# A change to a kernel

A Trainium2 kernel in raw Bass. Each change is traced through the code before it is run; then its result is given, and at the end why.

## The inputs

From the reference program:

~~~python
D_MODEL = 1024
BATCH = 1
SEQ = 256
DEPTH = 1
HEAD_DIM = 64
N_HEADS_MOBA = 8
N_HEADS_SB = 8
D_MOBA = N_HEADS_MOBA * HEAD_DIM
D_SB = N_HEADS_SB * HEAD_DIM
MOBA_BLOCK = 256
MOBA_TOP_K = 3
Q_CHUNK = 128
ROPE_THETA = 500000.0
ROPE_DIM = HEAD_DIM // 4
D_FF = 2816
FFN_RES = 0.5
EPS = 1e-6
D_IN = 3 * D_MOBA + 3 * D_SB + 2 * D_MODEL
NEG = -1e30
N_HEADS_FOX = 8
N_HEADS_DSA = 8
N_IDX_HEADS = 8
IDX_DIM = 64
TOPK_MAX = 256
Q_BLOCK = 128
N_BUCKETS = 32
MAX_DISTANCE = 128
NEG_INF = -1e30
FOX_W = N_HEADS_FOX * HEAD_DIM
DSA_W = N_HEADS_DSA * HEAD_DIM
IDX_Q_W = N_IDX_HEADS * IDX_DIM
IN_SPLITS = (FOX_W, FOX_W, FOX_W, N_HEADS_FOX,
             DSA_W, HEAD_DIM, HEAD_DIM,
             IDX_Q_W, IDX_DIM, N_IDX_HEADS,
             D_MODEL, D_MODEL)
IN_WIDTH = 3 * FOX_W + N_HEADS_FOX + DSA_W + 2 * HEAD_DIM + IDX_Q_W + IDX_DIM + N_IDX_HEADS + 2 * D_MODEL
_drawn_inputs = setup_inputs
def setup_inputs(seed=0):
    out = dict(first_inputs(seed))
    for name, value in second_inputs(seed + 1).items():
        if name != "x":
            out[name + "_2"] = value
    return out
def setup_inputs(seed=0):
    import zlib
    import numpy as np
    out = dict(_drawn_inputs(seed))
    spreads = {}
    factors = {'b_gate': 8.0,
     'ffn1_norm_2': 4.404,
     'mix_norm_2': 3.404,
     'b_forget_2': 41.151,
     'fox_q_norm_2': 8.0,
     'fox_k_norm_2': 8.0,
     'dsa_q_norm_2': 8.0,
     'dsa_k_norm_2': 8.0,
     'ffn2_norm_2': 7.235,
     'rel_bias_2': 3.108}
    for name, (base, spread) in spreads.items():
        noise = np.random.default_rng([zlib.crc32(name.encode()), seed]).standard_normal(out[name].shape)
        drawn = base * np.exp(spread * noise) if base else spread * noise
        out[name] = __import__('jax').numpy.asarray(drawn.astype(out[name].dtype))
    for name, factor in factors.items():
        out[name] = (out[name] * factor).astype(out[name].dtype)
    return out
~~~

## The kernel

This version passes the check below. Parts that the changes do not touch are left out, as marked.

~~~python
from contextlib import ExitStack
import concourse.bass as bass
from concourse import mybir
F32 = mybir.dt.float32
F32R = mybir.dt.float32r
I32 = mybir.dt.int32
ALU = mybir.AluOpType
ACT = mybir.ActivationFunctionType
AX_X = mybir.AxisListType.X
P = 128
SEQ = 256
DM = 1024
FF = 2816
HD = 64
NH = 8
HW = NH * HD
KC = DM // P
TT = SEQ // P
NB = 512
CH = 256
NCH = FF // CH
EPS = 1e-6
NEG = -1e30
TOPK = min(256, SEQ // 4)
SC = 384
SLOTS = 4
# ... lines 27 to 31 left out
BASE = {}
# ... lines 33 to 35 left out
    BASE[_ph] = _n
# ... lines 37 to 40 left out
PREP_OF = {"F0": 0, "M0": 1, "F1": 2, "F2": 3, "M1": 4, "F3": 5}
NARROW = BASE["M1"] + 2
NW = 208
# ... lines 44 to 50 left out
PHASES = ("F0", "M0", "F1", "F2", "M1", "F3")
STEPS = [(ph, i, us) for ph in PHASES for i, us in enumerate(steps_of(ph))]
def next_units(phase, i):
    n = next(k for k, s in enumerate(STEPS) if s[:2] == (phase, i)) + 1
    return STEPS[n][2] if n < len(STEPS) else []
# ... lines 56 to 82 left out
        for slot, kind, what in items_of(b):
# ... lines 84 to 112 left out
LAST_SLOT = 48
INV_FREQ = [500000.0 ** (-k * 2.0 / 16) for k in range(8)]
C_ID, C_CAUSAL, C_PAST, C_GE, C_ONE, C_LE, C_END = 0, 128, 512, 896, 1024, 1152, 1280
def build(nc, a, out):
    ctx = ExitStack()
    with ctx:
        def sb(name, shape, dt=F32):
            return ctx.enter_context(nc.sbuf_tensor(name, shape, dt))
        def sem(name):
            return ctx.enter_context(nc.semaphore(name))
        bank = [ctx.enter_context(nc.psum_tensor(f"bank{i}", [P, NB], F32)) for i in range(8)]
# ... lines 124 to 127 left out
        xg = sb("xg", [P, TT, DM])
        xT_hi = sb("xT_hi", [P, KC, SEQ], F32R)
        xT_lo = sb("xT_lo", [P, KC, SEQ], F32R)
        gain = [sb(f"gain{i}", [P, DM]) for i in range(2)]
        gate = sb("gate", [P, TT, 2 * DM])
        const = sb("const", [P, C_END])
# ... lines 134 to 139 left out
        def mb(name, shape, dt=F32):
            return mix.enter_context(nc.sbuf_tensor(name, shape, dt))
# ... lines 142 to 151 left out
        with late:
            kT_b = late.enter_context(nc.sbuf_tensor("kT_b", [P, HW // P, SEQ], F32))
# ... lines 154 to 158 left out
        index, work = gate[:, 1, DM:DM + SC], gate[:, 0, DM:DM + SC]
# ... lines 160 to 167 left out
        ss = cols(14)
        rstd = cols(14)
        nv, ny, nt = cols(16), cols(16), cols(16)
# ... lines 171 to 176 left out
        lgt = cols(16)
        m8 = cols(16)
        ngt = cols(2)
        freq = cols(8)
        cosr = cols(16)
        sinr = cols(16)
        posf = cols(2)
        bfor = cols(8)
        posi = sb("posi", [P, 2], I32)
        nyi = sb("nyi", [P, 16], I32)
# ... lines 187 to 199 stand in the diff
        x_turned = sem("x_turned")
        xT_hi_done = sem("xT_hi_done")
        xT_lo_done = sem("xT_lo_done")
        squared = sem("squared")
        rstd_done = sem("rstd_done")
# ... lines 205 to 234 left out
        mT_lo = sem("mT_lo")
        logf = sem("logf")
        lnf = sem("lnf")
        vrow_mm = sem("vrow_mm")
        vrow_sb = sem("vrow_sb")
        vrow_out = sem("vrow_out")
        table_in = sem("table_in")
        b_row_in = [sem("b_row_in0"), sem("b_row_in1")]
        pos_in = sem("pos_in")
        freq_set = sem("freq_set")
        ang_done = sem("ang_done")
        sin_done = sem("sin_done")
# ... lines 247 to 250 left out
        ident = const[:, C_ID:C_ID + P]
# ... lines 252 to 256 left out
        bias_rows = nc.dram_tensor("bias_rows", [NH, P, SC], F32).ap()
# ... lines 258 to 264 left out
        gains = ["ffn1_norm", "mix_norm", "ffn2_norm", "final_norm",
                 "ffn1_norm_2", "mix_norm_2", "ffn2_norm_2"]
# ... lines 267 to 275 stand in the diff
            return bank[2 + 2 * tt + n] if ph[0] == "F" else bank[2 * n + tt]
        def wait_quarter(eng, ph, q):
            if ph[0] == "F":
                if q < 3:
                    eng.wait_ge(tile_done, TILES[ph] + NCH + q + 1)
                else:
                    eng.wait_ge(unit_used, BASE[ph] + FFN_UNITS)
            elif q % 2 == 0:
                eng.wait_ge(tile_done, TILES[ph] + PROJ + 4 + q // 2 + 1)
            else:
                eng.wait_ge(unit_used, BASE[ph] + MIX_UNITS - 2 + 2 * (q // 2))
        def wait_chunk(eng, ph, j, tt):
            if tt == 0:
                eng.wait_ge(tile_done, TILES[ph] + j + 1)
            else:
                eng.wait_ge(unit_used, BASE[ph] + 2 * j + 2)
        def head_bank(it):
            return bank[6 + it.m % 2]
# ... lines 294 to 301 stand in the diff
            def put(u, dst, src):
                sp.dma_start(dst, src).then_inc(raw_in[u % SLOTS], 16)
            def load_gate_up(f, c, hf, u, i=0, k=0):
                free(u, i, k)
                slot = raw[u % SLOTS][:].rearrange("p (k n) -> p k n", k=4)
# ... lines 307 to 309 left out
            def load_rows(w, u, r0, rows, c0, width):
                free(u)
                slot = raw[u % SLOTS][:, 0:rows * width].rearrange("p (k n) -> p k n", k=rows)
# ... lines 313 to 316 left out
            def load_narrow(u, hf):
                free(u)
                slot = raw[u % SLOTS][:, 0:4 * NW].rearrange("p (k n) -> p k n", k=4)
# ... lines 320 to 323 left out
            for ph in PHASES:
                u0 = BASE[ph]
                if ph[0] == "F":
# ... lines 327 to 332 stand in the diff
                        load_gate_up(f, 1, 1, u0 + 3)
                        load_gate_up(f, 2, 0, u0 + 4)
                        load_gate_up(f, 2, 1, u0 + 5)
                        first = 3
                    else:
                        first = 1
# ... lines 339 to 359 left out
            for q, (tt, n) in enumerate(Q_FFN):
                sp.wait_ge(gained, 4 * 7 + q + 1)
                sp.dma_start(out[0, tt * P:(tt + 1) * P, n * NB:(n + 1) * NB],
                             x[:, tt, n * NB:(n + 1) * NB]).then_inc(stored, 16)
# ... lines 364 to 391 stand in the diff
                            pool.wait_ge(evac_dve, 2 * (g - 1))
                        pool.dma_start(b_row[g % 2][:], a["b_gate"][g * NB:(g + 1) * NB].partition_broadcast(P))\
                            .then_inc(b_row_in[g % 2], 16)
# ... lines 395 to 400 stand in the diff
                            pool.dma_start(hg[r * HD:(r + 1) * HD, k:k + 1],
                                           a[name].rearrange("(d o) -> d o", o=1)).then_inc(mix_in, 16)
                    pool.dma_start(bfor, a["b_forget_2"].partition_broadcast(P)).then_inc(mix_in, 16)
        MIX_IN = 16 * 10
        @block.scalar
        def _(act):
            chain = [0]
            def link(ins):
                chain[0] += 1
                ins.then_inc(act_chain, 1)
                act.wait_ge(act_chain, chain[0])
            def split_hi(u, i=0, k=0):
                n = 4 * NW if u in (NARROW, NARROW + 1) else UNIT
                act.wait_ge(raw_in[u % SLOTS], landed(u) + 16 * DMAS * (k // SLOTS) * i)
# ... lines 415 to 433 stand in the diff
                        act.wait_ge(tile_done, TILES[ph] + c + 2 * i + 1)
                    else:
                        act.wait_ge(unit_used, BASE[ph] + 2 * c + 2 + 4 * i)
                    g = GAIN_OF[ph]
                    act.activation(gsil[tt], bank[2 * (c % 2) + tt][:, 0:CH], ACT.Silu,
                                   scale=rstd[:, 2 * g + tt:2 * g + tt + 1]).then_inc(silu_done, 1)
            def hidden_hi(ph, c, i=0):
                act.wait_ge(h_turned, NCH * FFN_OF[ph] + c + 2 * i + 1)
                act.activation(hT_hi[:, bass.ds(2 * c + 4 * i, 2), :],
# ... lines 443 to 451 stand in the diff
                        silu(ph, j, i)
                        split_hi(u0 + 4 + 2 * j, i, 4)
                        hidden_hi(ph, j, i)
                        split_hi(u0 + 5 + 2 * j, i, 4)
                for s in range(NCH, NCH + 6):
# ... lines 457 to 459 left out
                    for u in us[:1]:
                        split_hi(u)
                    if s == NCH:
# ... lines 463 to 472 stand in the diff
                    def mv(dst, src, last=False):
                        ins = act.activation(dst, src, ACT.Copy, scale=r(tt))
                        if last:
                            ins.then_inc(evac_act, 1)
                    if j == 0:
                        act.wait_ge(rstd_done, g + 1)
                    for tt in range(TT):
                        src = bank[2 * (j % 2) + tt]
# ... lines 481 to 561 left out
                for slot in range(LAST_SLOT):
# ... lines 563 to 591 left out
                    if slot == 42:
                        act.wait_ge(gated if b == 1 else evac_dve, 8)
                        for br in range(2):
                            act.activation(gate[:, :, br * DM:(br + 1) * DM], gate[:, :, br * DM:(br + 1) * DM],
                                           ACT.Sigmoid).then_inc(sigmoid, 1)
                for u in next_units(ph, 12)[:]:
                    split_hi(u)
                for q, (tt, n) in enumerate(Q_MIX):
                    act.wait_ge(m_turned, 4 * b + q + 1)
                    act.activation(xT_hi[:, 4 * n:4 * n + 4, tt * P:(tt + 1) * P],
# ... lines 602 to 622 stand in the diff
        @block.vector
        def _(dve):
            chain = [0]
            def link(ins):
                chain[0] += 1
                ins.then_inc(dve_chain, 1)
                dve.wait_ge(dve_chain, chain[0])
            def split_lo(u, i=0, k=0):
                n = 4 * NW if u in (NARROW, NARROW + 1) else UNIT
                dve.wait_ge(hi_done, u + k * i + 1)
# ... lines 633 to 676 stand in the diff
                    dve.wait_ge(silu_done, 2 * NCH * FFN_OF[ph] + 2 * c + tt + 1 + 4 * i)
                    dve.scalar_tensor_tensor(hs[c % 2][tt], bank[2 * (c % 2) + tt][:, CH:2 * CH],
                                             rstd[:, 2 * g + tt:2 * g + tt + 1], gsil[tt],
                                             ALU.mult, ALU.mult).then_inc(h_done, 1)
            def hidden_lo(ph, c, i=0):
                dve.wait_ge(hT_hi_done, NCH * FFN_OF[ph] + c + 2 * i + 1)
                k = bass.ds(2 * c + 4 * i, 2)
                dve.tensor_tensor(hT_lo[:, k, :], bank[6 + c % 2][:].rearrange("p (k t) -> p k t", k=2),
# ... lines 685 to 693 stand in the diff
                        split_lo(u0 + 4 + 2 * j, i, 4)
                        hidden_lo(ph, j, i)
                        split_lo(u0 + 5 + 2 * j, i, 4)
                for s in range(NCH, NCH + 6):
# ... lines 698 to 700 left out
                    for u in us[:1]:
                        split_lo(u)
                    if s == NCH:
# ... lines 704 to 709 stand in the diff
                v = hss[:, 0:TT * n].rearrange("p (t h) -> p t h", t=TT)
                link(dve.tensor_reduce(v, tmp.rearrange("p t (h d) -> p t h d", d=HD), AX_X, ALU.add))
                link(rsqrt(hss[:, 0:TT * n], hss[:, 0:TT * n], TT * n, 1.0 / HD))
                for tt in range(TT):
                    ins = dve.tensor_tensor(dst[:, tt, :].rearrange("p (h d) -> p h d", d=HD),
                                            src[:, tt, :].rearrange("p (h d) -> p h d", d=HD),
                                            hss[:, tt * n:(tt + 1) * n].rearrange("p (h o) -> p h o", o=1)
                                            .to_broadcast([P, n, HD]), ALU.mult)
                return ins
# ... lines 719 to 725 stand in the diff
                    v = xg[:].rearrange("p t (h d) -> p t h d", d=HD)
                    tmp = y[1][:].rearrange("p t (k h d) -> p t k h d", k=4, d=8)
                    for tt in range(TT):
# ... lines 729 to 737 left out
                        dve.tensor_tensor(x2, t[2], t[3], ALU.add).then_inc(rows_ready, 1)
# ... lines 739 to 831 left out
                def top_round(k):
                    for tt, c in ((0, slice(0, P)), (1, slice(P, SC))):
                        src = index if k == 0 else work
# ... lines 835 to 853 left out
                def y_turned(it):
                    br, tt = it.what
                    dve.wait_ge(y_hi, 4 * b + 2 * br + tt + 1)
                    t = slice(tt * P, (tt + 1) * P)
# ... lines 858 to 865 stand in the diff
                            dve.wait_ge(unit_used, BASE[ph] + 20 + 2 * br + n + 1)
                        if q == 0:
                            dve.wait_ge(sigmoid, 2 * b + br + 1)
                        c = slice(n * NB, (n + 1) * NB)
                        gt = gate[:, tt, br * DM + n * NB:br * DM + (n + 1) * NB]
                        dst = xg[:, tt, c] if br == 0 else gt
                        ins = dve.tensor_tensor(dst, gt, bank[2 * n + tt][:], ALU.mult)
                        if br == 1:
                            link(ins)
                            ins = dve.tensor_tensor(xg[:, tt, c], xg[:, tt, c], gt, ALU.add)
                        ins.then_inc(merged, 1)
                rounds = {21 + k: k for k in range(TOPK // 8)}
                for slot in range(LAST_SLOT):
# ... lines 879 to 914 left out
                    if q in (0, 2):
                        for u in next_units(ph, j)[q // 2:q // 2 + 1]:
                            split_lo(u)
                    if slot == 45:
# ... lines 919 to 974 stand in the diff
                wait_quarter(dve, "F3", q)
                dve.scalar_tensor_tensor(x[:, tt, c], acc_bank("F3", tt, n)[:], 0.5, x[:, tt, c],
                                         ALU.mult, ALU.add).then_inc(gained, 1)
        @block.tensor
        def _(pe):
# ... lines 980 to 986 left out
            def four(u, tt, dst, k0, first, last, n=NB):
                for k4 in range(4):
                    mh, ml = rows(u, n, k4, 0, n)
# ... lines 990 to 1013 stand in the diff
                    for k in range(2):
                        ins = pe.transpose(bank[6 + c % 2][:, k * SEQ + tt * P:k * SEQ + (tt + 1) * P],
# ... lines 1016 to 1024 stand in the diff
                        turn_hidden(ph, j, i)
                        chunk(ph, 1 + j, 1, i)
                for d in range(NCH):
                    u = BASE[ph] + 2 * NCH + d
# ... lines 1029 to 1034 stand in the diff
                                      hT_hi, hT_lo, mh, ml, d == 0 and k == 0, d == NCH - 1 and k == 1)
                        if d == NCH - 1 and q < 3:
                            m.then_inc(tile_done, 1)
# ... lines 1038 to 1047 stand in the diff
                        pe.wait_ge(read_sem(was), was.read)
                    return bank[4 + it.i % 2]
# ... lines 1050 to 1124 left out
                def head(it):
# ... lines 1126 to 1135 left out
                    pe.matmul(O[:, HD:P], w[:, SEQ:SC], v[:, 1, :], start=False, stop=True).then_inc(head_out, 1)
                def y_turn(it):
                    br, tt = it.what
                    last = max(t.m for t in HEADS if t.b == b and (t.what[0] in ("moba", "fox")) == (br == 0))
                    pe.wait_ge(head_read, last + 1)
                    S = score_bank(it)
# ... lines 1142 to 1149 stand in the diff
                    if j == 0:
                        pe.wait_ge(xT_lo_done, 4 * PREP_OF[ph] + quarters(ph).index((tt, hf)) + 1)
                    if j >= 2 and hf == 0 and tt == 0:
                        if j - 2 < 6:
                            pe.wait_ge(evac_act, 12 * b + 2 * (j - 1))
                        elif b == 0:
                            pe.wait_ge(evac_dve, 2 * (j - 7))
                        else:
                            pe.wait_ge(gated, 2 * (j - 7))
                    m = four(u, tt, bank[2 * (j % 2) + tt][:, 0:n], 4 * hf, hf == 0, hf == 1, n)
                    if tt == 1:
                        m.then_inc(unit_used, 1)
                    elif hf == 1:
                        m.then_inc(tile_done, 1)
                def branch(br, q):
                    n, tt = divmod(q, 2)
                    u = u0 + 20 + 2 * br + n
                    pe.wait_ge(lo_done, u + 1)
                    ty = [t for t in ITEMS[b] if t.kind == "TY" and t.what == (br, tt)][0]
                    pe.wait_ge(read_d, ty.read)
                    if br == 0:
                        pe.wait_ge(gated if b else evac_dve, 8)
                    else:
# ... lines 1173 to 1182 stand in the diff
                        d = slot - it.slot
                        if (it.kind == "SM" and d == SM_AT["out"]) or (it.kind == "SB" and d == SB_AT["out"]):
# ... lines 1185 to 1190 left out
                            turn(it)
                        if it.kind in ("SM", "SB", "IX") and d == 0:
# ... lines 1193 to 1223 stand in the diff
                else:
                    mixer(int(ph[1]))
# ... lines 1226 to 1232 left out
def constants():
# ... lines 1234 to 1243 left out
    onehot = (np.arange(32)[:, None] == bucket[None, :]).astype(np.float32)
# ... lines 1245 to 1251 left out
    consts, onehot = constants()
# ... lines 1253 to 1263 left out
~~~

## The check

Each version is built for the chip and then run in the instruction-level simulator with its race detector on. The run must end, and the outputs must be finite and agree with the reference within bounds. A version can fail by a data race, a semaphore race, a deadlock, NaN or inf, wrong values, a read of memory that it has not written, or a refusal by the build. The simulator fills memory that was never written with NaN and refuses most reads of bytes that still belong to an earlier tile. The race detector takes semaphore waits and drains, with what follows from them, as order. Queue order serves between TensorE's matmuls and transposes, except in the row-tile case below; on another engine it does not order a compute instruction's write after an earlier compute instruction's read, whatever the distance. It also counts as data races, when nothing orders them, two engines on one PSUM bank and 32-partition quadrant, reads included; two matmuls from different row tiles of one tiling mode into one bank and quadrant; and two Pool instructions in which different Q7 cores both read or both write the same 16 partitions, the cores being counted from each operand's start partition. A wait on an engine's compute instruction covers its earlier compute instructions. Most reads of SBUF or PSUM bytes last written under another tensor's name are refused, padding included.

## Change 1, to the kernel above

~~~diff
--- before.py
+++ after.py
@@ -187,13 +187,16 @@
         ki = sb("ki", [P, 16], I32)
         hs = [[gate[:, 1, DM + (2 * i + t) * CH:DM + (2 * i + t + 1) * CH] for t in range(TT)] for i in range(2)]
         gsil = [gate[:, 0, DM + t * CH:DM + (t + 1) * CH] for t in range(TT)]
-        onehot = gate[:, 1, 0:SC]
+        onehot = gate[0:32, 1, 0:SC]
+        gain_zf = gate[:, 1, 0:DM]
+        lag_rows = gate[0:NH, 1, SC:2 * SC]
         raw_in = [sem(f"raw_in{i}") for i in range(SLOTS)]
         hi_done = sem("hi_done")
         lo_done = sem("lo_done")
         unit_used = sem("unit_used")
         tile_done = sem("tile_done")
-        x_in = sem("x_in")
+        x_in = [sem("x_in0"), sem("x_in1")]
+        ident_in = sem("ident_in")
         const_in = sem("const_in")
         gain_in = sem("gain_in")
         gained = sem("gained")
@@ -267,9 +270,11 @@
         GAIN_OF = {"F0": 0, "M0": 1, "F1": 2, "Z": 3, "F2": 4, "M1": 5, "F3": 6}
         Q_FFN = [(0, 0), (0, 1), (1, 0), (1, 1)]
         Q_MIX = [(0, 0), (1, 0), (0, 1), (1, 1)]
-        PREV = {"M0": "F0", "F1": "M0", "F2": "F1", "M1": "F2", "F3": "M1"}
+        PREV = dict(zip(PHASES[1:], PHASES))
+        NEXT = dict(zip(PHASES, PHASES[1:]))
+        EARLY = {"M0": 1, "F1": 2, "F2": 1, "M1": 1, "F3": 2}
         def quarters(ph):
-            return Q_MIX if ph in ("F1", "F3") else Q_FFN
+            return Q_MIX if ph in ("F0", "F1", "F3") else Q_FFN
         def turn_banks(ph):
             return [4, 5, 6, 7] if ph in ("F0", "F1", "F3") else [0, 1, 6, 7]
         def acc_bank(ph, tt, n):
@@ -294,8 +299,10 @@
         block = ctx.enter_context(nc.Block())
         @block.sync
         def _(sp):
-            sp.dma_start(x[:, 0, :], a["x"][0, 0:P, :]).then_inc(x_in, 16)
-            sp.dma_start(x[:, 1, :], a["x"][0, P:SEQ, :]).then_inc(x_in, 16)
+            def load_x(n):
+                c = slice(n * NB, (n + 1) * NB)
+                for tt in range(TT):
+                    sp.dma_start(x[:, tt, c], a["x"][0, tt * P:(tt + 1) * P, c]).then_inc(x_in[n], 16)
             def free(u, i=0, k=0):
                 if u >= SLOTS:
                     sp.wait_ge(lo_done, u + k * i - SLOTS + 1)
@@ -327,6 +334,8 @@
                     f = FFN_OF[ph]
                     for c in range(1):
                         for hf in range(2):
+                            if ph == "F0":
+                                load_x(hf)
                             load_gate_up(f, c, hf, u0 + 2 * c + hf)
                     if ph == "F0":
                         load_gate_up(f, 1, 0, u0 + 2)
@@ -364,28 +373,24 @@
             sp.wait_ge(stored, 16 * 4)
         @block.gpsimd
         def _(pool):
-            pool.dma_start(gain[0][:], a[gains[0]].partition_broadcast(P)).then_inc(gain_in, 16)
-            pool.dma_start(const[:], a["consts"]).then_inc(const_in, 16)
-            pool.dma_start(onehot[0:32, :], a["onehot"]).then_inc(table_in, 16)
-            pool.dma_start(lgt[0:32, 0:NH], a["rel_bias_2"]).then_inc(table_in, 16)
+            pool.dma_start(const[:, P:], a["consts"][:, P:]).then_inc(const_in, 16)
             for t in range(TT):
                 pool.dma_start(posi[:, t:t + 1], a["positions"][0, t * P:(t + 1) * P]
                                .rearrange("(p o) -> p o", o=1)).then_inc(pos_in, 16)
             for k in range(8):
                 m = nc.gpsimd.memset(freq[:, k:k + 1], INV_FREQ[k])
             m.then_inc(freq_set, 1)
-            for g in range(2):
-                pool.wait_ge(vrow_sb, 4 * g + 4)
-                src = gate[:, 0, 0:4 * SC] if g == 0 else gate[:, 1, SC:5 * SC]
-                pool.dma_start(bias_rows[4 * g:4 * g + 4].rearrange("h p c -> p h c"),
-                               src.rearrange("p (h c) -> p h c", h=4)).then_inc(vrow_out, 16)
-            pool.wait_ge(vrow_out, 32)
+            pool.dma_start(onehot, a["onehot"]).then_inc(table_in, 16)
+            pool.dma_start(lgt[0:32, 0:NH], a["rel_bias_2"]).then_inc(table_in, 16)
             for m in range(1, 7):
-                pool.wait_ge(gain_in, 16 * m)
                 if m >= 2:
-                    pool.wait_ge(gained, 4 * (m - 1))
+                    pool.wait_ge(gain_in, 16 * (m - 1))
+                    pool.wait_ge(gained, 4 * (5 if m == 5 else m - 1))
                 pool.dma_start(gain[m % 2][:], a[gains[m]].partition_broadcast(P)).then_inc(gain_in, 16)
                 if m == 1:
+                    pool.wait_ge(vrow_sb, 1)
+                    pool.dma_start(bias_rows, lag_rows.rearrange("h (o c) -> h o c", o=1).to_broadcast([NH, P, SC]))\
+                        .then_inc(vrow_out, 16)
                     pool.wait_ge(unit_used, BASE["F0"] + FFN_UNITS)
                     for g in range(4):
                         if g >= 2:
@@ -395,6 +400,7 @@
                 if m == 5:
                     pool.wait_ge(unit_used, BASE["F2"] + FFN_UNITS)
                     skew = bass.AP(bias_rows.tensor, P - 1, [[SC - 1, P], [P * SC, NH], [1, SEQ]])
+                    pool.wait_ge(vrow_out, 16)
                     pool.dma_start(toep[:], skew).then_inc(mix_in, 16)
                     for k, name in enumerate(("fox_q_norm_2", "fox_k_norm_2", "dsa_q_norm_2", "dsa_k_norm_2")):
                         for r in range(2):
@@ -415,19 +421,29 @@
                 if u >= SLOTS:
                     act.wait_ge(unit_used, u + k * i - SLOTS + 1)
                 act.activation(w_hi[u % SLOTS][:, 0:n], raw[u % SLOTS][:, 0:n], ACT.Copy).then_inc(hi_done, 1)
-            def prep(ph):
-                p = PREP_OF[ph]
-                for q, (tt, n) in enumerate(quarters(ph)):
-                    act.wait_ge(x_turned, 4 * p + q + 1)
+            def turned_hi(ph, qs):
+                for q in qs:
+                    tt, n = quarters(ph)[q]
+                    act.wait_ge(x_turned, 4 * PREP_OF[ph] + q + 1)
                     act.activation(xT_hi[:, 4 * n:4 * n + 4, tt * P:(tt + 1) * P],
                                    bank[turn_banks(ph)[q]][:].rearrange("p (k t) -> p k t", k=4),
                                    ACT.Copy).then_inc(xT_hi_done, 1)
-                square(GAIN_OF[ph])
-            def square(g):
+            def square(g, after):
                 for tt in range(TT):
-                    act.wait_ge(gained, 4 * (g + 1) if g != 3 else 13)
-                    act.activation(gate[:, tt, 0:DM], x[:, tt, :], ACT.Square,
+                    act.wait_ge(gained, after[tt])
+                    if 2 * g + tt > 0:
+                        act.wait_ge(squared, 2 * g + tt)
+                    act.activation(gate[:, 0, 0:DM], x[:, tt, :], ACT.Square,
                                    accum_out=ss[:, 2 * g + tt:2 * g + tt + 1]).then_inc(squared, 1)
+            def squares(ph):
+                g = GAIN_OF[ph]
+                if ph == "F2":
+                    square(3, (14, 16))
+                    square(4, (18, 20))
+                elif quarters(ph) == Q_MIX:
+                    square(g, (4 * g + 3, 4 * g + 4))
+                else:
+                    square(g, (4 * g + 2, 4 * g + 4))
             def silu(ph, c, i=0):
                 for tt in range(TT):
                     if tt == 0:
@@ -443,9 +459,16 @@
                                bank[6 + c % 2][:].rearrange("p (k t) -> p k t", k=2), ACT.Copy).then_inc(hT_hi_done, 1)
             def ffn(ph):
                 u0 = BASE[ph]
-                prep(ph)
-                for u in next_units(ph, 0):
-                    split_hi(u)
+                if ph == "F0":
+                    split_hi(u0)
+                    turned_hi(ph, (0, 1))
+                    split_hi(u0 + 1)
+                    turned_hi(ph, (2, 3))
+                else:
+                    turned_hi(ph, range(4))
+                split_hi(u0 + 2)
+                squares(ph)
+                split_hi(u0 + 3)
                 act.wait_ge(rstd_done, GAIN_OF[ph] + 1)
                 with act.Fori(0, (NCH - 1) // 2) as i:
                     for j in range(2):
@@ -463,10 +486,18 @@
                         hidden_hi(ph, NCH - 1)
                     for u in us[1:]:
                         split_hi(u)
+                    if ph == "F0" and s == NCH + 1:
+                        act.wait_ge(vrow_mm, 1)
+                        act.activation(lag_rows, bank[1][0:NH, 0:SC], ACT.Copy).then_inc(vrow_sb, 1)
+                    if ph == "F0" and s == NCH + 2:
+                        act.wait_ge(ang_done, 1)
+                        act.activation(sinr, sinr, ACT.Sin).then_inc(sin_done, 1)
+                        act.activation(cosr, cosr, ACT.Sin).then_inc(sin_done, 1)
             def mixer(b):
                 ph = ("M0", "M1")[b]
                 g = GAIN_OF[ph]
-                prep(ph)
+                turned_hi(ph, range(4))
+                squares(ph)
                 def r(tt):
                     return rstd[:, 2 * g + tt:2 * g + tt + 1]
                 def evac(j):
@@ -602,21 +633,12 @@
                                    bank[4 + q][:].rearrange("p (k t) -> p k t", k=4), ACT.Copy).then_inc(mT_hi, 1)
                 for u in next_units(ph, 13):
                     split_hi(u)
-            for g in range(2):
-                for h in range(4):
-                    act.wait_ge(vrow_mm, 4 * g + h + 1)
-                    dst = gate[:, 0, h * SC:(h + 1) * SC] if g == 0 else gate[:, 1, (h + 1) * SC:(h + 2) * SC]
-                    act.activation(dst, bank[h][:, 0:SC], ACT.Copy).then_inc(vrow_sb, 1)
-            act.wait_ge(ang_done, 1)
-            act.activation(sinr, sinr, ACT.Sin).then_inc(sin_done, 1)
-            act.activation(cosr, cosr, ACT.Sin).then_inc(sin_done, 1)
-            for u in STEPS[0][2]:
-                split_hi(u)
-            act.wait_ge(vrow_out, 32)
+            act.dma_start(gain[0][:, 0:NB], a[gains[0]][0:NB].partition_broadcast(P)).then_inc(x_in[0], 16)
+            act.dma_start(ident, a["consts"][:, 0:P]).then_inc(ident_in, 16)
+            act.dma_start(gain[0][:, NB:], a[gains[0]][NB:].partition_broadcast(P)).then_inc(x_in[1], 16)
             ffn("F0")
             mixer(0)
             ffn("F1")
-            square(3)
             ffn("F2")
             mixer(1)
             ffn("F3")
@@ -633,44 +655,78 @@
                 s = u % SLOTS
                 dve.tensor_tensor(w_lo[s][:, 0:n], raw[s][:, 0:n], w_hi[s][:, 0:n], ALU.subtract).then_inc(lo_done, 1)
             def rsqrt(dst, src, n, mean):
-                link(dve.tensor_scalar(nv[:, 0:n], src, mean, EPS, ALU.mult, ALU.add))
-                link(dve.tensor_scalar(nyi[:, 0:n], nv[:, 0:n].bitcast(I32), 1, None, ALU.logical_shift_right))
-                link(dve.tensor_scalar(nyi[:, 0:n], nyi[:, 0:n], -1.0, float(0x5F3759DF), ALU.mult, ALU.add))
-                y0 = nyi[:, 0:n].bitcast(F32)
-                for k in range(4):
-                    y1 = dst if k == 3 else ny[:, 0:n]
-                    link(dve.tensor_tensor(nt[:, 0:n], y0, y0, ALU.mult))
-                    link(dve.tensor_tensor(nt[:, 0:n], nt[:, 0:n], nv[:, 0:n], ALU.mult))
-                    link(dve.tensor_scalar(nt[:, 0:n], nt[:, 0:n], -0.5, 1.5, ALU.mult, ALU.add))
-                    ins = dve.tensor_tensor(y1, y0, nt[:, 0:n], ALU.mult)
-                    if k < 3:
+                v, t, y0 = nv[:, 0:n], nt[:, 0:n], nyi[:, 0:n]
+                link(dve.tensor_scalar(v, src, mean, EPS, ALU.mult, ALU.add))
+                link(dve.tensor_scalar(y0, v.bitcast(I32), 1, None, ALU.logical_shift_right))
+                dve.tensor_scalar(v, v, -0.5, None, ALU.mult)
+                link(dve.tensor_scalar(y0, y0, -1.0, float(0x5F3759DF), ALU.mult, ALU.add))
+                y0 = y0.bitcast(F32)
+                for k in range(3):
+                    y1 = dst if k == 2 else ny[:, 0:n]
+                    link(dve.tensor_tensor(t, y0, y0, ALU.mult))
+                    link(dve.tensor_tensor(t, t, v, ALU.mult))
+                    ins = dve.scalar_tensor_tensor(y1, t, 1.5, y0, ALU.add, ALU.mult)
+                    if k < 2:
                         link(ins)
                     y0 = y1
                 return ins
-            def residual(ph, scale):
+            def residual(ph, q):
                 prev = PREV.get(ph)
+                g = 3 if ph == "F2" else GAIN_OF[ph]
+                tt, n = quarters(ph)[q]
+                c = slice(n * NB, (n + 1) * NB)
+                if prev:
+                    wait_quarter(dve, prev, q)
+                    link(dve.scalar_tensor_tensor(x[:, tt, c], acc_bank(prev, tt, n)[:],
+                                                  1.0 if prev[0] == "M" else 0.5, x[:, tt, c], ALU.mult, ALU.add))
+                w = gain_zf if ph == "F2" else gain[g % 2][:]
+                dve.tensor_tensor(xg[:, tt, c], x[:, tt, c], w[:, c], ALU.mult).then_inc(gained, 1)
+            def turned_lo(ph, q):
+                tt, n = quarters(ph)[q]
+                dve.wait_ge(xT_hi_done, 4 * PREP_OF[ph] + q + 1)
+                t = slice(tt * P, (tt + 1) * P)
+                dve.tensor_tensor(xT_lo[:, 4 * n:4 * n + 4, t],
+                                  bank[turn_banks(ph)[q]][:].rearrange("p (k t) -> p k t", k=4),
+                                  xT_hi[:, 4 * n:4 * n + 4, t], ALU.subtract).then_inc(xT_lo_done, 1)
+            def seam(ph):
                 g = GAIN_OF[ph]
-                dve.wait_ge(gain_in, 16 * (g + 1))
-                for q, (tt, n) in enumerate(quarters(ph)):
-                    c = slice(n * NB, (n + 1) * NB)
-                    if prev and ph != "F2":
-                        wait_quarter(dve, prev, q)
-                        link(dve.scalar_tensor_tensor(x[:, tt, c], acc_bank(prev, tt, n)[:], scale, x[:, tt, c],
-                                                      ALU.mult, ALU.add))
-                    dve.tensor_tensor(xg[:, tt, c], x[:, tt, c], gain[g % 2][:, c], ALU.mult).then_inc(gained, 1)
-            def prep(ph):
-                p, g = PREP_OF[ph], GAIN_OF[ph]
-                for q, (tt, n) in enumerate(quarters(ph)):
-                    dve.wait_ge(xT_hi_done, 4 * p + q + 1)
-                    t = slice(tt * P, (tt + 1) * P)
-                    dve.tensor_tensor(xT_lo[:, 4 * n:4 * n + 4, t],
-                                      bank[turn_banks(ph)[q]][:].rearrange("p (k t) -> p k t", k=4),
-                                      xT_hi[:, 4 * n:4 * n + 4, t], ALU.subtract).then_inc(xT_lo_done, 1)
-                rms(g)
+                if g:
+                    dve.wait_ge(gain_in, 16 * g)
+                if ph == "F2":
+                    link(dve.tensor_tensor(gain_zf, gain[1][:], gain[0][:], ALU.mult))
+                if ph == "F0":
+                    for h in range(2):
+                        dve.wait_ge(x_in[h], 16 * 3)
+                        residual(ph, 2 * h)
+                        residual(ph, 2 * h + 1)
+                        split_lo(h)
+                        turned_lo(ph, 2 * h)
+                        turned_lo(ph, 2 * h + 1)
+                    return
+                order = ("r0", "r1", "r2", "l0", "l1", "r3", "l2", "l3") if quarters(ph) == Q_MIX else \
+                        ("r0", "r1", "l0", "r2", "l1", "r3", "l2", "l3")
+                for what in order:
+                    (residual if what[0] == "r" else turned_lo)(ph, int(what[1]))
             def rms(g):
                 dve.wait_ge(squared, 2 * (g + 1))
                 rsqrt(rstd[:, 2 * g:2 * g + 2], ss[:, 2 * g:2 * g + 2], 2, 1.0 / DM).then_inc(rstd_done, 1)
                 dve.wait_ge(rstd_done, g + 1)
+            def two_norms():
+                r3, r4 = rstd[:, 6:8], rstd[:, 8:10]
+                for tt in range(TT):
+                    dve.wait_ge(squared, 6 + tt + 1)
+                    dve.tensor_tensor(x[:, tt, :], x[:, tt, :], gain[1][:], ALU.mult).then_inc(gained, 2)
+                rms(3)
+                dve.wait_ge(squared, 10)
+                link(dve.tensor_tensor(ss[:, 8:10], ss[:, 8:10], r3, ALU.mult))
+                link(dve.tensor_tensor(ss[:, 8:10], ss[:, 8:10], r3, ALU.mult))
+                link(rsqrt(r4, ss[:, 8:10], 2, 1.0 / DM))
+                dve.tensor_tensor(r4, r4, r3, ALU.mult).then_inc(rstd_done, 1)
+                dve.wait_ge(rstd_done, 5)
+            def scale_x():
+                for tt in range(TT):
+                    ins = dve.tensor_scalar(x[:, tt, :], x[:, tt, :], rstd[:, 6 + tt:7 + tt], None, ALU.mult)
+                link(ins)
             def hidden(ph, c, i=0):
                 g = GAIN_OF[ph]
                 for tt in range(TT):
@@ -685,9 +741,13 @@
                                   hT_hi[:, k, :], ALU.subtract).then_inc(hT_lo_done, 1)
             def ffn(ph):
                 u0 = BASE[ph]
-                prep(ph)
-                for u in next_units(ph, 0):
-                    split_lo(u)
+                seam(ph)
+                split_lo(u0 + 2)
+                if ph == "F2":
+                    two_norms()
+                else:
+                    rms(GAIN_OF[ph])
+                split_lo(u0 + 3)
                 with dve.Fori(0, (NCH - 1) // 2) as i:
                     for j in range(2):
                         hidden(ph, j, i)
@@ -704,6 +764,24 @@
                         hidden_lo(ph, NCH - 1)
                     for u in us[1:]:
                         split_lo(u)
+                    if ph == "F0" and s == NCH + 1:
+                        angles()
+                    if ph == "F2" and s == NCH + 1:
+                        scale_x()
+            def angles():
+                dve.wait_ge(pos_in, 32)
+                dve.wait_ge(freq_set, 1)
+                link(dve.tensor_copy(posf, posi[:]))
+                for tt in range(TT):
+                    ins = dve.tensor_scalar(sinr[:, 8 * tt:8 * tt + 8], freq, posf[:, tt:tt + 1], None, ALU.mult)
+                link(ins)
+                link(dve.tensor_scalar(ki[:], sinr, 0.15915494309189535, None, ALU.mult))
+                link(dve.tensor_copy(cosr, ki[:]))
+                for part in (-6.28125, -0.0019350051879882812, -3.0199159819567953e-07):
+                    link(dve.scalar_tensor_tensor(sinr, cosr, part, sinr, ALU.mult, ALU.add))
+                link(dve.tensor_scalar(sinr, sinr, 3.1415925, -3.1415925, ALU.min, ALU.max))
+                link(dve.scalar_tensor_tensor(cosr, sinr, -1.0, sinr, ALU.mult, ALU.max))
+                dve.tensor_scalar(cosr, cosr, -1.0, 1.5707963267948966, ALU.mult, ALU.add).then_inc(ang_done, 1)
             def head_norm(src, dst, n):
                 tmp = gate[:, :, 3 * NB:3 * NB + n * HD]
                 link(dve.tensor_tensor(tmp, src, src, ALU.mult))
@@ -719,7 +797,9 @@
             def mixer(b):
                 ph = ("M0", "M1")[b]
                 g = GAIN_OF[ph]
-                prep(ph)
+                seam(ph)
+                rms(g)
+                dve.wait_ge(const_in, 16)
                 def rotate():
                     dve.wait_ge(evac_act, 4)
                     dve.wait_ge(sin_done, 2)
@@ -858,8 +938,9 @@
                     k = slice(4 * br, 4 * br + 4)
                     dve.tensor_tensor(xT_lo[:, k, t], bank[4 + it.i % 2][:].rearrange("p (k t) -> p k t", k=4),
                                       xT_hi[:, k, t], ALU.subtract).then_inc(read_d, 1)
-                def merge(br):
-                    for q, (tt, n) in enumerate(Q_MIX):
+                def merge(br, qs=range(4)):
+                    for q in qs:
+                        tt, n = Q_MIX[q]
                         if tt == 0:
                             dve.wait_ge(tile_done, TILES[ph] + PROJ + 2 * br + n + 1)
                         else:
@@ -919,56 +1000,24 @@
                         merge(0)
                 for u in next_units(ph, 12):
                     split_lo(u)
-                merge(1)
-                for q, (tt, n) in enumerate(Q_MIX):
+                def merged_lo(q):
+                    tt, n = Q_MIX[q]
                     dve.wait_ge(mT_hi, 4 * b + q + 1)
                     t = slice(tt * P, (tt + 1) * P)
                     dve.tensor_tensor(xT_lo[:, 4 * n:4 * n + 4, t],
                                       bank[4 + q][:].rearrange("p (k t) -> p k t", k=4),
                                       xT_hi[:, 4 * n:4 * n + 4, t], ALU.subtract).then_inc(mT_lo, 1)
+                for h in range(2):
+                    merge(1, (2 * h, 2 * h + 1))
+                    merged_lo(2 * h)
+                    merged_lo(2 * h + 1)
                 for u in next_units(ph, 13):
                     split_lo(u)
-            dve.wait_ge(pos_in, 32)
-            dve.wait_ge(freq_set, 1)
-            link(dve.tensor_copy(posf, posi[:]))
-            for tt in range(TT):
-                ins = dve.tensor_scalar(sinr[:, 8 * tt:8 * tt + 8], freq, posf[:, tt:tt + 1], None, ALU.mult)
-            link(ins)
-            link(dve.tensor_scalar(ki[:], sinr, 0.15915494309189535, None, ALU.mult))
-            link(dve.tensor_copy(cosr, ki[:]))
-            for part in (-6.28125, -0.0019350051879882812, -3.0199159819567953e-07):
-                link(dve.scalar_tensor_tensor(sinr, cosr, part, sinr, ALU.mult, ALU.add))
-            link(dve.tensor_scalar(sinr, sinr, 3.1415925, -3.1415925, ALU.min, ALU.max))
-            link(dve.scalar_tensor_tensor(cosr, sinr, -1.0, sinr, ALU.mult, ALU.max))
-            dve.tensor_scalar(cosr, cosr, -1.0, 1.5707963267948966, ALU.mult, ALU.add).then_inc(ang_done, 1)
-            dve.wait_ge(x_in, 32)
-            residual("F0", 0.5)
-            for u in STEPS[0][2]:
-                split_lo(u)
             ffn("F0")
-            residual("M0", 0.5)
             mixer(0)
-            residual("F1", 1.0)
             ffn("F1")
-            dve.wait_ge(gain_in, 16 * 4)
-            for q, (tt, n) in enumerate(Q_FFN):
-                c = slice(n * NB, (n + 1) * NB)
-                wait_quarter(dve, "F1", q)
-                ins = dve.scalar_tensor_tensor(x[:, tt, c], acc_bank("F1", tt, n)[:], 0.5, x[:, tt, c],
-                                               ALU.mult, ALU.add)
-            ins.then_inc(gained, 1)
-            rms(3)
-            dve.wait_ge(rstd_done, 4)
-            for tt in range(TT):
-                ins = dve.scalar_tensor_tensor(x[:, tt, :], x[:, tt, :], rstd[:, 6 + tt:7 + tt], gain[1][:],
-                                               ALU.mult, ALU.mult)
-            ins.then_inc(gained, 3)
-            dve.wait_ge(gained, 16)
-            residual("F2", 0.5)
             ffn("F2")
-            residual("M1", 0.5)
             mixer(1)
-            residual("F3", 1.0)
             ffn("F3")
             for q, (tt, n) in enumerate(Q_FFN):
                 c = slice(n * NB, (n + 1) * NB)
@@ -990,24 +1039,42 @@
                     m = three(dst, lambda z, k=k0 + k4: z[:, k, tt * P:(tt + 1) * P], xT_hi, xT_lo, mh, ml,
                               first and k4 == 0, last and k4 == 3)
                 return m
-            def prep(ph):
-                p = PREP_OF[ph]
-                for q, (tt, n) in enumerate(quarters(ph)):
-                    pe.wait_ge(gained, 4 * GAIN_OF[ph] + q + 1)
-                    for k in range(4):
-                        ins = pe.transpose(bank[turn_banks(ph)[q]][:, k * P:(k + 1) * P],
-                                           xg[:, tt, n * NB + k * P:n * NB + (k + 1) * P], ident)
-                    ins.then_inc(x_turned, 1)
-            def chunk(ph, c, hf, i=0, first=False):
-                u = BASE[ph] + 2 * c + hf
-                pe.wait_ge(lo_done, u + 1 + 4 * i)
+            def turn_x(ph, q):
+                tt, n = quarters(ph)[q]
+                pe.wait_ge(gained, 4 * (3 if ph == "F2" else GAIN_OF[ph]) + q + 1)
+                for k in range(4):
+                    ins = pe.transpose(bank[turn_banks(ph)[q]][:, k * P:(k + 1) * P],
+                                       xg[:, tt, n * NB + k * P:n * NB + (k + 1) * P], ident)
+                ins.then_inc(x_turned, 1)
+            def begin(ph, batch):
+                if ph == "F0":
+                    for hf in range(2):
+                        turn_x(ph, 2 * hf)
+                        turn_x(ph, 2 * hf + 1)
+                        batch(0, hf)
+                        batch(1, hf)
+                    return
+                turn_x(ph, EARLY[ph])
+                batch(0, 0)
+                for q in range(EARLY[ph] + 1, 4):
+                    turn_x(ph, q)
+                batch(0, 1)
+                batch(1, 0)
+                batch(1, 1)
+            def chunk_tile(ph, c, hf, tt, i=0):
+                m = four(BASE[ph] + 2 * c + hf, tt, bank[2 * (c % 2) + tt][:], 4 * hf, hf == 0, hf == 1)
+                if tt == 1:
+                    m.then_inc(unit_used, 1)
+                elif hf == 1:
+                    m.then_inc(tile_done, 1)
+            def first_chunk(ph, tt, hf):
+                pe.wait_ge(lo_done, BASE[ph] + hf + 1)
+                pe.wait_ge(xT_lo_done, 4 * PREP_OF[ph] + quarters(ph).index((tt, hf)) + 1)
+                chunk_tile(ph, 0, hf, tt)
+            def chunk(ph, c, hf, i=0):
+                pe.wait_ge(lo_done, BASE[ph] + 2 * c + hf + 1 + 4 * i)
                 for tt in range(TT):
-                    if first:
-                        pe.wait_ge(xT_lo_done, 4 * PREP_OF[ph] + quarters(ph).index((tt, hf)) + 1)
-                    m = four(u, tt, bank[2 * (c % 2) + tt][:], 4 * hf, hf == 0, hf == 1)
-                    if tt == 0 and hf == 1:
-                        m.then_inc(tile_done, 1)
-                m.then_inc(unit_used, 1)
+                    chunk_tile(ph, c, hf, tt, i)
             def turn_hidden(ph, c, i=0):
                 for tt in range(TT):
                     pe.wait_ge(h_done, 2 * NCH * FFN_OF[ph] + 2 * c + tt + 1 + 4 * i)
@@ -1016,9 +1083,7 @@
                                            hs[c % 2][tt][:, k * P:(k + 1) * P], ident)
                 ins.then_inc(h_turned, 1)
             def ffn(ph):
-                prep(ph)
-                chunk(ph, 0, 0, first=True)
-                chunk(ph, 0, 1, first=True)
+                begin(ph, lambda tt, hf: first_chunk(ph, tt, hf))
                 with pe.Fori(0, (NCH - 1) // 2) as i:
                     for j in range(2):
                         chunk(ph, 1 + j, 0, i)
@@ -1029,6 +1094,8 @@
                     pe.wait_ge(lo_done, u + 1)
                     pe.wait_ge(hT_lo_done, NCH * FFN_OF[ph] + d + 1)
                     for q, (tt, n) in enumerate(Q_FFN):
+                        if d == NCH - 1 and q == 3 and ph in NEXT:
+                            turn_x(NEXT[ph], 0)
                         for k in range(2):
                             mh, ml = rows(u, DM, k, n * NB)
                             m = three(acc_bank(ph, tt, n)[:], lambda z: z[:, 2 * d + k, tt * P:(tt + 1) * P],
@@ -1038,10 +1105,16 @@
                     m.then_inc(unit_used, 1)
                     if d == 0:
                         turn_hidden(ph, NCH - 1)
+                    if ph == "F0" and d == 1:
+                        pe.wait_ge(table_in, 32)
+                        pe.matmul(bank[1][0:NH, 0:SC], lgt[0:32, 0:NH], onehot, start=True, stop=True)\
+                            .then_inc(vrow_mm, 1)
             def mixer(b):
                 ph = ("M0", "M1")[b]
                 u0 = BASE[ph]
-                prep(ph)
+                if b == 0:
+                    pe.wait_ge(const_in, 16)
+                    pe.wait_ge(vrow_sb, 1)
                 def score_bank(it):
                     if it.i >= 2:
                         was = FLAT[it.i - 2]
@@ -1142,8 +1215,7 @@
                     for k in range(4):
                         ins = pe.transpose(S[:, k * P:(k + 1) * P], y[br][:, tt, k * P:(k + 1) * P], ident)
                     ins.then_inc(scored, 1)
-                def project(j, q):
-                    hf, tt = divmod(q, 2)
+                def project(j, hf, tt):
                     u = u0 + 2 * j + hf
                     pe.wait_ge(lo_done, u + 1)
                     n = NB if proj_at[b][j] is not None else NW
@@ -1173,10 +1245,11 @@
                         pe.wait_ge(merged, 8 * b + q + 1)
                     m = four(u, tt, bank[2 * n + tt][:], 4 * br, True, True)
                     m.then_inc(unit_used if tt else tile_done, 1)
-                for slot in range(LAST_SLOT):
+                begin(ph, lambda tt, hf: project(0, hf, tt))
+                for slot in range(4, LAST_SLOT):
                     j, q = divmod(slot, 4)
                     if j < PROJ:
-                        project(j, q)
+                        project(j, q // 2, q % 2)
                     elif slot < 44:
                         branch(0, q)
                     for it in ITEMS[b]:
@@ -1193,31 +1266,38 @@
                             scores(it)
                         if it.kind == "TY" and d == 0:
                             y_turn(it)
-                for q in range(4):
-                    branch(1, q)
-                for q, (tt, n) in enumerate(Q_MIX):
+                def turn_merged(q):
+                    tt, n = Q_MIX[q]
                     pe.wait_ge(merged, 8 * b + 4 + q + 1)
                     for k in range(4):
                         ins = pe.transpose(bank[4 + q][:, k * P:(k + 1) * P],
                                            xg[:, tt, n * NB + k * P:n * NB + (k + 1) * P], ident)
                     ins.then_inc(m_turned, 1)
-                for n in range(2):
-                    for hf in range(2):
-                        u = u0 + 24 + 2 * n + hf
-                        pe.wait_ge(lo_done, u + 1)
-                        for tt in range(TT):
-                            pe.wait_ge(mT_lo, 4 * b + Q_MIX.index((tt, hf)) + 1)
-                            m = four(u, tt, bank[2 * n + tt][:], 4 * hf, hf == 0, hf == 1)
-                            if tt == 0 and hf == 1:
-                                m.then_inc(tile_done, 1)
+                def output(n, hf, tt):
+                    u = u0 + 24 + 2 * n + hf
+                    pe.wait_ge(lo_done, u + 1)
+                    pe.wait_ge(mT_lo, 4 * b + Q_MIX.index((tt, hf)) + 1)
+                    m = four(u, tt, bank[2 * n + tt][:], 4 * hf, hf == 0, hf == 1)
+                    if tt == 1:
                         m.then_inc(unit_used, 1)
-            pe.wait_ge(table_in, 32)
-            for h in range(NH):
-                if h >= 4:
-                    pe.wait_ge(vrow_sb, h - 3)
-                pe.matmul(bank[h % 4][:, 0:SC], lgt[0:32, h:h + 1].to_broadcast([32, P]), onehot[0:32, :],
-                          start=True, stop=True).then_inc(vrow_mm, 1)
-            pe.wait_ge(const_in, 16)
+                    elif hf == 1:
+                        m.then_inc(tile_done, 1)
+                for q in range(3):
+                    branch(1, q)
+                turn_merged(0)
+                turn_merged(1)
+                branch(1, 3)
+                output(0, 0, 0)
+                turn_merged(2)
+                turn_merged(3)
+                output(0, 0, 1)
+                for n, hf in ((0, 1), (1, 0), (1, 1)):
+                    output(n, hf, 0)
+                    if (n, hf) == (1, 1):
+                        turn_x(NEXT[ph], 0)
+                        turn_x(NEXT[ph], 1)
+                    output(n, hf, 1)
+            pe.wait_ge(ident_in, 16)
             for ph in PHASES:
                 if ph[0] == "F":
                     ffn(ph)
~~~

### Trace

1. The diff, hunk by hunk.
- `onehot` becomes `gate[0:32, 1, 0:SC]`; new views `gain_zf` (`gate[:, 1, 0:DM]`) and `lag_rows` (`gate[0:NH, 1, SC:2*SC]`); `x_in` becomes two semaphores; `ident_in` is new.
- `NEXT` and `EARLY` are new; F0 uses `Q_MIX` order.
- sync: `load_x(n)` loads x by column half, ahead of units 0 and 1.
- gpsimd: gain 0 and the identity move to ACT; one `bias_rows` DMA from `lag_rows`; gain waits shift; `vrow_out` is waited for at m == 5.
- scalar: `turned_hi`, `square` on `gate[:, 0, 0:DM]` only, `squares`, a new F0 opening, lag row and sines inside F0.
- vector: three-step `rsqrt`, `seam`, `two_norms`, `scale_x`, `angles`, `merge` and `merged_lo` by halves.
- tensor: `turn_x`, `begin`, early turns of the next phase, one lag matmul into bank 1, and a reordered tail of `mixer`.

2. F0 opening. `x_in[h]` receives two x DMAs and one half of gain 0, which is 48, and DVE waits for `16 * 3`. PE waits for `ident_in` 16. DVE does r0, r1, `split_lo(0)`, l0, l1; ACT does `split_hi(0)`, then the two turns; PE turns 0 and 1, then runs both tiles of half 0. Half 1 repeats this. Every wait points backward in that chain, so it closes.

3. Gains. `gain_in` now counts from m = 1, and `seam` waits for `16 * g`. For F2 g is 4, so 64, meaning m = 1..4 have landed. Gain 4 replaces gain 2 after `gained` 12. Gain 5 overwrites `gain[1]` after 20, reached by the last multiply in `two_norms`. Gain 6 overwrites `gain[0]` after 20, and its last reader was the `gain_zf` product. M1 turns start at 21. The counts agree.

4. Double norm. With z = x·g3, the second sum of squares is scaled by r3 twice, and r4 is multiplied by r3. xg holds x·g3·g4, so the combined scale is right. DVE overwrites x tile 0 after `squared` 7, which follows `gained` 14. ACT squares again at 18 and 20. `scale_x` runs after `squared` 10. `rsqrt` keeps -v/2 and forms (t + 1.5)·y; three steps from the bit seed are ample. The unlinked in-place multiply of v is covered by the next link's wait.

5. Do the early turns hit busy banks? F0 to M0: turn 0 uses bank 0 while quarter 3 accumulates in bank 5. The last readers of bank 0 are the silu and hidden of chunk 10, covered by `turn_hidden`'s `h_done` waits. Turn 1 uses bank 1, the lag bank, after `pe.wait_ge(vrow_sb, 1)`. M0 to F1: turns 0 and 1 use banks 4 and 5, whose merged transposes were read before `mT_lo` 2. They overwrite only columns k 0..3 of `xT_hi`, while the last output reads k 4..7. These close.

6. `lag_rows` as DMA source. The DMA increments `vrow_out`; the only printed wait is gpsimd's at m == 5. M0 later fills `gate[:, 1, ...]` with its gates. The removed `act.wait_ge(vrow_out, 32)` used to protect that area. The gate writers presumably follow `b_row_in`, from later DMAs of gpsimd, but the Trainium skill's DMA page says that DMAs on one queue are not ordered in completion. The exact gate writes lie in lines left out, so this is a possible data race, with the DMA issued a whole phase earlier in practice.

7. Mixer tail: which units are split when? Units are `u0 + 20 + 2*br + n` for the branches (20..23) and `u0 + 24 + 2*n + hf` for the output (24..27), so `MIX_UNITS` is 28. `steps_of` is left out, but its use bounds it. Each slot step splits at most two units of `next_units(ph, j)`, at q = 0 and q = 2, for j = 0..11. With two units in step 0, steps 1..12 cover at most units 2..25. `next_units(ph, 13)` must give F1's first units, since `ffn` now starts its own splits at `u0 + 2`. Hence `next_units(ph, 12)` is units 26 and 27.

8. What does unit 27 need? `split_hi` has `act.wait_ge(unit_used, u + k * i - SLOTS + 1)`: BASE + 27 - 4 + 1 = BASE + 24. Unit 27 reuses the slot of unit 23. The increment to BASE + 24 comes from unit 23's second tile, that is `branch(1, 3)`: n = 1, tt = 1, u = u0 + 23, `m.then_inc(unit_used if tt else tile_done, 1)`. Unit 26 needs only BASE + 23, given by `branch(1, 1)`.

9. DVE order at that point: `for u in next_units(ph, 12): split_lo(u)` stands ahead of `merge(1, (2 * h, 2 * h + 1))`. `split_lo(27)` waits for `hi_done` BASE + 28, so no quarter of `merge(1)` can start before ACT has split unit 27.

10. PE order now: `branch(1, 0)`, `branch(1, 1)`, `branch(1, 2)`, `turn_merged(0)`, `turn_merged(1)`, `branch(1, 3)`. `turn_merged(0)` waits for `merged` 8*b + 5. In M0 that is 5: the four of `merge(0)` plus the first of `merge(1)`.

11. Is there another route to `merged` 5? `merge(0)` supplies 1..4 only, and the fifth comes from DVE's `merge(1)`. So PE waits for DVE's merge, DVE waits for ACT's `hi_done` of unit 27, ACT waits for `unit_used` BASE + 24, and only PE's `branch(1, 3)`, queued behind the blocked transpose, supplies that. The former order ran all four branches before any merged transpose, so ACT was released there. The cycle holds on every schedule.

12. Rest of the tail: `output(0, 0, 0)` needs `mT_lo` 1 and unit 24, split at slot 44; its bank 0 has been read by merge quarter 0. Merged turns 2 and 3 follow `branch(1, 3)`, so their writes of k 4..7 do not meet its reads. Nothing else there goes wrong.

13. Weighing. The norms, gains and early turns close. Two faults stand: the unwaited source of the `bias_rows` DMA, which depends on unprinted writers and on how DMA completion is ordered, and the four-engine-order cycle in M0's tail, which follows from SLOTS = 4 and the unit numbers. The cycle is the certain one, resting only on two units per step in the unprinted `steps_of`. The forecast is a hang in M0 with PE at `turn_merged(0)`.

Verdict before the run: it deadlocks (chance of passing: 9 in 100).

### Result

The version deadlocked.

~~~text
DeadlockException: Deadlock detected!
simulate(): machine quiescent with 27 timeline(s) still parked — deadlock:
  core 0 I-1034: parked on SemWait { wait: SyncWait { sync_type: semaphore, id: 106, ant_name: Some("unit_used"), wait_mode: sem_ge_imm, wait_value: Some(57), wait_reg: None }, receive_overhead_ns: 8 }
  core 0 I-2305: parked on SemWait { wait: SyncWait { sync_type: semaphore, id: 104, ant_name: Some("hi_done"), wait_mode: sem_ge_imm, wait_value: Some(61), wait_reg: None }, receive_overhead_ns: 7 }
  core 0 I-4936: parked on SemWait { wait: SyncWait { sync_type: semaphore, id: 146, ant_name: Some("merged"), wait_mode: sem_ge_imm, wait_value: Some(5), wait_reg: None }, receive_overhead_ns: 29 }
[cut]
~~~

## Trying a fix

Step 11 found this cycle: ACT's 57 is 33 + 24, DVE's 61 is 33 + 28, PE's `merged` 5 is `turn_merged(0)`; the list is cut. `merge(1, (0, 1))` must precede unit 27's `split_lo`; moving that loop keeps PE's early turns.

~~~diff
--- before.py
+++ after.py
@@ -999,6 +999,4 @@
                     if slot == 45:
                         merge(0)
-                for u in next_units(ph, 12):
-                    split_lo(u)
                 def merged_lo(q):
                     tt, n = Q_MIX[q]
@@ -1010,4 +1008,7 @@
                 for h in range(2):
                     merge(1, (2 * h, 2 * h + 1))
+                    if h == 0:
+                        for u in next_units(ph, 12):
+                            split_lo(u)
                     merged_lo(2 * h)
                     merged_lo(2 * h + 1)
~~~

The first two quarters of `merge(1)` need only `branch(1, 0)` and `branch(1, 1)`, so `merged` reaches 6, both turns run, and `branch(1, 3)` releases units 27's two splits. `merged_lo` follows, and the unit order is unchanged. M1 takes the same lines. What remains is a fault that the hang hid in F1 or later, or the `lag_rows` read; there the later `b_row` writes on the same rings likely give the order. Chance of passing: 76 in 100.

The patched version passed the check.

The run confirms that moving the DVE loop cures the hang; it was not run on a chip. "need only" in the forecast is false: `merge(1)` also waits for `sigmoid`. Unit 26's split moved too, though only unit 27's had to. ACT still splits before its copies, so these wait for `branch(1, 3)`; by the printed order, moving its splits behind the first two copies would free those two. Behind all four it would hang again: the third copy waits, through `turn_merged(2)`, for `merged` 7, which DVE gives only after unit 27's `split_lo`. The `b_row` order rests on left-out gate writers.

## Why change 1 failed

The rule comes from the code: each engine meets its waits in queue order, so a cycle of waits through several queues never opens. The earlier kernel had the same split-before-merge order on DVE and the same splits before the copies on ACT; what protected it was PE running all four branches before any merged transpose. A chip would hang too: the semaphore waits are unsatisfiable, a cause that the Trainium skill's page Debugging Trainium Hangs names.

The trace in hindsight. The forecast was right. Step 11 decided it, on the unit numbers of steps 7 and 8. Step 13 is false in "four-engine-order cycle": step 11's own chain, and the message, hold three engines, PE, DVE and ACT. Step 7 rested on the left-out `steps_of`; the waits on unit 60, together with the cure by moving that loop alone, confirm that u0 + 27 belongs to `next_units(ph, 12)`. Step 6 rested on left-out gate writers ("presumably follow `b_row_in`"). Completion order is not the whole question there: within one ring a later packet's write comes after an earlier packet's read. The patched version has that `bias_rows` DMA unchanged, and the checker raised no race, so step 13's "Two faults stand" is not borne out; whether a chip is safe stays open.

To carry over. When an instruction that waits is moved ahead of one that other queues wait for, follow its wait back through the queues that must supply it, and check that none of them stands behind a wait that only the overtaken instruction meets. Here that was a weight split whose slot only the later matmul frees; compute such a slot-reuse wait as a number.
